# A change to a kernel

A Trainium2 kernel in raw Bass. Each change is traced through the code before it is run; then its result is given, and at the end why.

## The inputs

From the reference program:

~~~python
D_MODEL = 2048
BATCH = 1
SEQ = 256
DEPTH = 1
MIX_WIDTH = D_MODEL
ATTN_WIDTH = MIX_WIDTH // 2
CONV_WIDTH = MIX_WIDTH - ATTN_WIDTH
N_HEADS = 8
HEAD_DIM = ATTN_WIDTH // N_HEADS
QK_DIM = HEAD_DIM // 2
CONV_K = 3
D_FF = ((8 * D_MODEL + 3 * 256 - 1) // (3 * 256)) * 256
N_BUCKETS = 32
MAX_DISTANCE = 128
Q_BLOCK = 128
NORM_EPS = 1e-6
SUBLN_EPS = 1e-5
IN_COLS = 3 * ATTN_WIDTH + 3 * CONV_WIDTH
N_META = 16
HEAD_DIM_2 = 64
RWKV_HEADS = 16
RWKV_WIDTH = RWKV_HEADS * HEAD_DIM_2
FOX_HEADS = 16
FOX_WIDTH = FOX_HEADS * HEAD_DIM_2
DECAY_LORA = 96
AAA_LORA = 96
GATE_LORA = 256
D_FF_2 = -(-8 * D_MODEL // (3 * 256)) * 256
RMS_EPS = 1e-6
GN_EPS = 64e-5
ATTN_SCALE = HEAD_DIM_2 ** -0.5
RWKV_SPLITS = (RWKV_WIDTH, 2 * RWKV_WIDTH, 3 * RWKV_WIDTH,
               3 * RWKV_WIDTH + DECAY_LORA, 3 * RWKV_WIDTH + DECAY_LORA + AAA_LORA)
RWKV_COLS = 3 * RWKV_WIDTH + DECAY_LORA + AAA_LORA + GATE_LORA
FOX_SPLITS = (FOX_WIDTH, 2 * FOX_WIDTH, 3 * FOX_WIDTH)
def setup_inputs(seed=0):
    out = dict(first_inputs(seed))
    for name, value in second_inputs(seed + 1).items():
        if name != "x":
            out[name + "_2"] = value
    return out
def setup_inputs(seed=0):
    import zlib
    import numpy as np
    out = dict(_drawn_inputs(seed))
    spreads = {}
    factors = {'lambda_q1': 3.548,
     'lambda_q2': 56.63,
     'norm1_g_2': 2.999,
     'rwkv_w2_2': 8.0,
     'rwkv_a0_2': 7.363,
     'rwkv_k_k_2': 64.0,
     'rwkv_k_a_2': 5.288,
     'rwkv_gn_w_2': 30.381,
     'rwkv_gn_b_2': 64.0,
     'fox_q_norm_g_2': 8.0,
     'fox_k_norm_g_2': 8.0,
     'norm2_g_2': 8.0}
    for name, (base, spread) in spreads.items():
        noise = np.random.default_rng([zlib.crc32(name.encode()), seed]).standard_normal(out[name].shape)
        drawn = base * np.exp(spread * noise) if base else spread * noise
        out[name] = __import__('jax').numpy.asarray(drawn.astype(out[name].dtype))
    for name, factor in factors.items():
        out[name] = (out[name] * factor).astype(out[name].dtype)
    return out
~~~

## The kernel

This version passes the check below. Parts that the changes do not touch are left out, as marked.

~~~python
import math
from contextlib import ExitStack
import numpy as np
import concourse.bass as bass
from concourse import mybir
P = 128
D = 2048
SEQ = 256
META = 16
TOK = META + SEQ
KT = D // P
FF = 5632
# ... lines 13 to 110 left out
def transformer_pair_kernel(nc, a, out, table_at):
    ctx = ExitStack()
    with ctx:
        sb = lambda name, shape, dt=F32: ctx.enter_context(nc.sbuf_tensor(name, shape, dt))
# ... lines 115 to 125 left out
        rstd = sb("rstd", [P, TOK])
# ... lines 127 to 134 left out
        arena = sb("arena", [P, ARENA])
# ... lines 136 to 146 left out
        G_PRE, G_POST, G_FPRE, G_FPOST, G_CONV, W_CONV, G_SUBLN = 0, 16, 32, 48, 64, 72, 96
# ... lines 148 to 153 left out
        X = slice(META, TOK)
        def cols(w, kt0, col, step, width=UNIT_C):
            v = w.rearrange("(k p) n -> p k n", p=P)
            def src(i):
                c = bass.ds(col + step * i, width) if step else slice(col, col + width)
# ... lines 159 to 536 left out
        def take_tiles(lin, i, g, dst, op1=None):
            for m in range(4):
                wait_tile(lin, i, g, m)
                nc.vector.tensor_tensor(dst(m), psum[:, first_bank(lin, i, g) + m, 0:SEQ], rstd[:, X],
                                        ALU.mult).then_inc(acc_free, 1)
        def ffn_evac(lin, q):
            n = lin.iters * q
            def evac(i, g):
                if g == 0:
                    take_tiles(lin, i, 0, lambda m: gate_n[:, m])
                else:
                    take_tiles(lin, i, 1, lambda m: up_n[:, m])
                    nc.vector.wait_ge(silu_done, n + i + 1)
                    nc.vector.wait_ge(acc_free, lin.t0 + 8 * i + 8)
                    nc.vector.tensor_tensor(hid[:, bass.ds(4 * i, 4), :], gate_s, up_n, ALU.mult) \
                        .then_inc(hid_done, 1)
            return evac
        def ffn_silu(lin, q):
            def silu(i):
                nc.scalar.wait_ge(acc_free, lin.t0 + 8 * i + 4)
                nc.scalar.activation(gate_s, gate_n, ACT.Silu).then_inc(silu_done, 1)
            return {5: silu}
        SQ = area(14400, KT, TOK)
        sq_done, sums_done, mean_done, var_done, inv_done, rstd_done = (
            sem(n) for n in ("sq_done", "sums_done", "mean_done", "var_done", "inv_done", "rstd_done"))
        NORM = {n: q for q, n in enumerate(("pre", "fpre", "n1", "n2"))}
        sum_sq = sb("sum_sq", [P, TOK])
        def norm_inv(name, tok, bank=4):
            n = tok.stop - tok.start
            def f():
                nc.vector.wait_ge(mean_done, NORM[name] + 1)
                nc.vector.tensor_scalar(inv[:, tok], psum[:, bank, 0:n], 1.0 / D, RMS_EPS,
                                        ALU.mult, ALU.add).then_inc(var_done, 1)
                nc.vector.wait_ge(var_done, NORM[name] + 1)
                nc.vector.reciprocal(inv[:, tok], inv[:, tok]).then_inc(inv_done, 1)
            return f
        def norm_rstd(name, tok):
            def f():
                nc.scalar.wait_ge(inv_done, NORM[name] + 1)
                nc.scalar.activation(rstd[:, tok], inv[:, tok], ACT.Sqrt).then_inc(rstd_done, 1)
            return f
        ACT_BASE, LO_BASE, at, at_lo = {}, {}, 0, 0
        for n in ("w_in", "w_out", "ffn", "down", "rkv", "branch", "w_o", "ffn2", "down2"):
            ACT_BASE[n], LO_BASE[n] = at, at_lo
            at += L[n].iters if n.startswith("down") else KT
            at_lo += L[n].iters if n.startswith("down") else KT
        PREV = {"ffn": "w_out", "w_o": "branch", "ffn2": "w_o"}
        def parts_free(name, k):
            if name in PREV:
                nc.scalar.wait_ge(unit_used, L[PREV[name]].u1 - 3 + k // 4)
            elif name == "rkv":
                nc.scalar.wait_ge(unit_used, L["down"].u1)
            elif name == "branch":
                last = side_count(L["gates"], L["gates"].u1 - 1)
                if k < 12:
                    nc.scalar.wait_ge(side_used, 3 * last + k // 4 + 1)
                else:
                    nc.scalar.wait_ge(unit_used, L["gates"].u1)
        def part_hi(name, src, k, tok, gain=None):
            if k % 4 == 0:
                parts_free(name, k)
            nc.scalar.activation(act_hi[:, k, tok], src, ACT.Copy,
                                 scale=1.0 if gain is None else gain).then_inc(act_hi_ready, 1)
        def part_lo(name, src, k, tok, gain=None):
            nc.vector.wait_ge(act_hi_ready, ACT_BASE[name] + k + 1)
            hi = act_hi[:, k, tok].bitcast(F32)
            if gain is None:
                nc.vector.tensor_tensor(act_lo[:, k, tok], src, hi, ALU.subtract) \
                    .then_inc(act_lo_ready, 1)
            else:
                nc.vector.scalar_tensor_tensor(out=act_lo[:, k, tok], in0=src, scalar=gain, in1=hi,
                                               op0=ALU.mult, op1=ALU.subtract) \
                    .then_inc(act_lo_ready, 1)
        def parts_wait(name, units=4):
            def hook(s):
                return lambda: nc.tensor.wait_ge(act_lo_ready, LO_BASE[name] + 4 * (s + 1))
            return {s: [hook(s)] for s in range(units)}
        def both(*hooks):
            out = {}
            for h in hooks:
                for s, fs in h.items():
                    out.setdefault(s, []).extend(fs)
            return out
        f_out = area(0, KT, SEQ)
        f_sq = area(KT * SEQ, KT, SEQ)
        f_gain = area(2 * KT * SEQ, KT, SEQ)
# ... lines 623 to 632 stand in the diff
                self.squares, self.parts = (SQ, n_part) if squares is None else (squares, parts)
            def group_square(self, g):
                nc.scalar.activation(self.squares[:, 4 * g:4 * g + 4, 0:self.tok.stop - self.tok.start],
                                     res[:, 4 * g:4 * g + 4, self.tok], ACT.Square).then_inc(group_sq, 1)
            def group_part(self, g):
                n, v = self.tok.stop - self.tok.start, nc.vector
                v.wait_ge(group_sq, 4 * self.nth + g + 1)
                one, two = self.squares[:, 4 * g:4 * g + 2, 0:n], self.squares[:, 4 * g + 2:4 * g + 4, 0:n]
                v.tensor_tensor(one, one, two, ALU.add).then_inc(group_half, 1)
                v.wait_ge(group_half, 4 * self.nth + g + 1)
                v.tensor_tensor(self.parts[:, g, 0:n], one[:, 0], one[:, 1], ALU.add).then_inc(group_sum, 1)
            def group_mean(self):
                n = self.tok.stop - self.tok.start
                for g in range(4):
                    nc.tensor.wait_ge(group_sum, 4 * self.nth + g + 1)
                    mm = nc.tensor.matmul(psum[:, self.bank, 0:n], ones[:, :], self.parts[:, g, 0:n],
                                          start=g == 0, stop=g == 3)
                mm.then_inc(mean_done, 1)
        class Post(GroupNorm):
            def __init__(self, q, lin, gain, nxt, gain_next, tok, norm):
                GroupNorm.__init__(self, q + 1, tok, bank=NORM_BANK)
                self.q, self.t0, self.gain = q, lin.t1 - KT, gain
                self.nxt, self.gain_next, self.tok, self.norm = nxt, gain_next, tok, norm
            def square(self, g):
                nc.scalar.wait_ge(acc_free, self.t0 + 4 * g + 4)
                nc.scalar.activation(f_sq[:, 4 * g:4 * g + 4], f_out[:, 4 * g:4 * g + 4],
                                     ACT.Square).then_inc(post_sq, 1)
            def by_gain(self, g):
                for k in range(4 * g, 4 * g + 4):
                    ins = nc.scalar.activation(f_gain[:, k], f_out[:, k], ACT.Copy, scale=self.gain(k))
                ins.then_inc(post_gain, 1)
            def square_last(self):
                for k in range(12, KT):
                    nc.scalar.wait_ge(acc_free, self.t0 + k + 1)
                    nc.scalar.activation(f_sq[:, k], f_out[:, k], ACT.Square).then_inc(post_sq, 1)
            def sqrt_table(self):
                nc.scalar.activation(half_a0[:, 0:1], lam[:, 7:8], ACT.Sqrt)
            def part(self, g):
                v, n = nc.vector, 2 * self.q + g + 1
                v.wait_ge(post_sq, 7 * self.q + g + 1)
                one, two = f_sq[:, 4 * g:4 * g + 2], f_sq[:, 4 * g + 2:4 * g + 4]
                v.tensor_tensor(one, one, two, ALU.add).then_inc(post_half, 1)
                v.wait_ge(post_half, n)
                v.tensor_tensor(f_part[:, g], one[:, 0], one[:, 1], ALU.add).then_inc(post_part, 1)
            def mean_part(self, g):
                nc.tensor.wait_ge(post_part, 2 * self.q + g + 1)
                nc.tensor.matmul(psum[:, POST_BANK[self.q], 0:SEQ], ones[:, :], f_part[:, g],
                                 start=g == 0, stop=False, skip_group_check=True)
            def mean_last(self):
                for k in range(8, KT):
                    nc.tensor.wait_ge(post_sq, 7 * self.q + (3 if k < 12 else k - 8))
                    mm = nc.tensor.matmul(psum[:, POST_BANK[self.q], 0:SEQ], ones[:, :], f_sq[:, k],
                                          start=False, stop=k == KT - 1, skip_group_check=True)
                mm.then_inc(post_mean, 1)
            def std(self):
                nc.scalar.wait_ge(post_mean, self.q + 1)
                nc.scalar.activation(inv[:, X], psum[:, POST_BANK[self.q], 0:SEQ], ACT.Sqrt,
                                     scale=1.0 / D, bias=lam[:, 7:8]).then_inc(post_std, 1)
            def rstd(self):
# ... lines 692 to 704 stand in the diff
                for k in range(5):
# ... lines 706 to 719 stand in the diff
                for k in range(4 * g, 4 * g + 4):
                    nc.scalar.wait_ge(post_added, 7 * self.q + min(k + 1, g + 4))
                    part_hi(self.nxt, res[:, k, self.tok], k, self.tok, self.gain_next(k))
            def lo(self, g):
                for k in range(4 * g, 4 * g + 4):
                    part_lo(self.nxt, res[:, k, self.tok], k, self.tok, self.gain_next(k))
            def act_first(self):
                self.square_last()
                self.std()
                unit_hi(L[self.nxt], 0, 1)
                self.hi(0)
            def act_hooks(self, rstd_at):
                return {1: [lambda: self.by_gain(3), lambda: self.hi(1), lambda: self.group_square(0)],
                        3: [lambda: self.hi(2), lambda: self.group_square(1)],
                        4: [lambda: self.hi(3), lambda: self.group_square(2), lambda: self.group_square(3)],
                        rstd_at: [norm_rstd(self.norm, self.tok)]}
            def dve_hooks(self):
                return {0: [self.rstd, self.add_first],
                        1: [lambda: self.add(1)],
                        2: [lambda: self.lo(1), lambda: self.add(2)],
                        3: [lambda: self.lo(2), lambda: self.group_part(0), lambda: self.add(3)],
                        4: [lambda: self.lo(3)] + [lambda g=g: self.group_part(g) for g in (1, 2, 3)]}
            def norm_inv(self):
                norm_inv(self.norm, self.tok, NORM_BANK)()
                nc.vector.wait_ge(rstd_done, NORM[self.norm] + 1)
            def bank_wait(self):
                return {NORM_BANK: (var_done, NORM[self.norm] + 1)}
        def copy_tiles(lin, i, g, dst):
            for m in range(4):
                wait_tile(lin, i, g, m)
                nc.vector.tensor_copy(dst(m), psum[:, m, 0:SEQ]).then_inc(acc_free, 1)
        x_in = area(0, 2, D)
        meta_in = area(2 * D, D)
        line_tab = area(3 * D, 2, SEQ + P - 1)
        rows_in = area(3 * D + 800, 2, P)
        bias_in = area(3 * D + 800 + 256, HEADS)
        s_x = [sem(f"x_loaded{g}") for g in range(4)]
        s_meta, s_ident, s_tab, s_line, s_lam = (
            sem(n) for n in ("meta_loaded", "ident_loaded", "tables_loaded", "line_tables_loaded",
                             "lambda_loaded"))
        s_rows = [sem("rows_loaded0"), sem("rows_loaded1")]
        cleared = sem("cleared")
        x_of = lambda g: [("x", k) for k in range(4 * g, 4 * g + 4)]
        line_of = lambda n: [("line", 2 * n), ("line", 2 * n + 1)]
        start_pe = Order(sem("start_pe"), x_of(0) + ["vec0"] + x_of(1) + x_of(2) + x_of(3) + ["vec1"]
                         + [("line", h) for h in range(HEADS)])
        start_act = Order(sem("start_act"), [("x", k) for k in range(1, KT, 2)]
                          + ["exp_lambda"])
        start_dve = Order(sem("start_dve"), x_of(0)[::2] + ["vec"] + x_of(1)[::2] + x_of(2)[::2]
                          + x_of(3)[::2] + ["vec1", "l_mul", "l_sum", "subln"]
                          + line_of(0) + line_of(1) + ["lambda"] + line_of(2) + line_of(3))
        lines_out, bias_loaded = sem("lines_out"), [sem("bias_loaded0"), sem("bias_loaded1")]
        ROWS = ([("norm_mix_pre", 0, G_PRE), ("norm_mix_post", 0, G_POST), ("norm_ffn_pre", 0, G_FPRE),
                 ("norm_ffn_post", 0, G_FPOST), ("conv_norm_gain", 0, G_CONV), ("conv_w", 0, W_CONV),
                 ("subln_gain", 0, G_SUBLN)]
                + [("norm1_g_2", 1, G_N1), ("norm2_g_2", 1, G_N2), ("rwkv_a0_2", 1, V_A0),
                   ("rwkv_k_k_2", 1, V_KK), ("rwkv_k_a_2", 1, V_KA), ("rwkv_r_k_2", 1, V_RK),
                   ("rwkv_gn_w_2", 1, V_GNW), ("rwkv_gn_b_2", 1, V_GNB)])
        def start_sp():
            sp = nc.sync
            sp.dma_start(meta_in[0:META], a["meta_tokens_2"]).then_inc(s_meta, 16)
            sp.dma_start(tab[:, 0:P], a["tables"][:, 0:P]).then_inc(s_ident, 16)
            x = a["x"][0].rearrange("(t p) d -> p t d", p=P)
            def quarter(g):
                c = slice(512 * g, 512 * g + 512)
                sp.dma_start(x_in[:, :, c], x[:, :, c]).then_inc(s_x[g], 16)
            lin = L["w_in"]
            quarter(0)
            quarter(1)
            for u in range(4):
                sp.dma_start(w_raw[:, u], lin.units[u](0)).then_inc(raw_ready[u], 16)
                if u == 0:
                    quarter(2)
                    quarter(3)
        def rows_load(eng, group):
            eng.wait_ge(cleared, 1)
            n = 0
            for name, g, r in ROWS:
                if g != group:
                    continue
# ... lines 800 to 827 left out
        def start_sp_late():
# ... lines 829 to 833 left out
            for n, name in enumerate(("lambda_q1", "lambda_k1", "lambda_q2", "lambda_k2")):
                sp.dma_start(lam_in[:, n, :], a[name].broadcast_to([P, QK])).then_inc(s_lam, 16)
        lines = area(3 * D + 800 + 256 + 8, HEADS, SEQ + P - 1)
        def start_pe_x(g):
# ... lines 838 to 842 left out
            for m in range(4):
# ... lines 844 to 847 left out
                c = slice(k * P, (k + 1) * P)
# ... lines 849 to 861 left out
        def start_pe_lines(n):
# ... lines 863 to 867 left out
            for h in (2 * n, 2 * n + 1):
                if h >= 2:
                    pe.wait_ge(*start_dve.after(("line", h - 2)))
                pe.matmul(psum[:, 6 + h % 2, 0:SEQ + P - 1],
                          bias_in[0:BUCKETS, h:h + 1].broadcast_to([BUCKETS, P]),
# ... lines 873 to 962 left out
        def mixer_pe(side):
# ... lines 964 to 973 left out
            for i in range(H + 1):
                if i < H:
# ... lines 976 to 979 left out
                    for b in range(2):
                        for c in range(2):
                            r = slice(c * QK, (c + 1) * QK)
# ... lines 983 to 988 left out
                if i > 0:
# ... lines 990 to 1002 left out
                    hc = slice(h * P, (h + 1) * P)
# ... lines 1004 to 1015 left out
            for h in range(H):
                if h >= 4:
                    pe.wait_ge(*at_dve.after(("a", h - 4)))
                pe.matmul(psum[:, 2 + h % 4, 0:SEQ], ident[0:H, h:h + 1].broadcast_to([H, P]),
# ... lines 1020 to 1030 left out
        def mixer_act(side):
# ... lines 1032 to 1038 left out
            for i in range(H + 1):
                if i < H:
# ... lines 1041 to 1043 left out
                    for r in range(4):
                        b, c = divmod(r, 2)
                        n = P * (b + 1)
                        col = slice(2 * P * b + c * n, 2 * P * b + (c + 1) * n)
# ... lines 1048 to 1081 left out
            s.activation(rstd[:, X], inv[:, X], ACT.Sqrt).then_inc(*at_act.did("crstd"))
# ... lines 1083 to 1086 left out
        def mixer_dve(side):
            v = nc.vector
            side(6)
            for i in range(H + 1):
                if i < H:
# ... lines 1092 to 1102 left out
                    b1 = bias[:, i % 2].unsqueeze(1)
                    v.scalar_tensor_tensor(out=s0, in0=p0, scalar=QK ** -0.5,
                                           in1=b1[:, :, P:SEQ].broadcast_to([P, 2, P]),
                                           op0=ALU.mult, op1=ALU.add).then_inc(*at_dve.did(("s0", i)))
                    v.scalar_tensor_tensor(out=s1, in0=p1, scalar=QK ** -0.5,
                                           in1=b1.broadcast_to([P, 2, SEQ]),
# ... lines 1109 to 1174 left out
            for j in range(CT + 3):
                if j < CT:
                    v.scalar_tensor_tensor(out=hc_t[:, j], in0=gb_t[:, j], scalar=va(G_CONV + j),
                                           in1=rstd[:, X], op0=ALU.mult, op1=ALU.mult) \
# ... lines 1179 to 1181 left out
        def conv_evac(t):
# ... lines 1183 to 1185 left out
            nc.vector.tensor_tensor(dst, psum[:, SIDE_BANK + t % 2, 0:SEQ], rstd[:, X], ALU.mult) \
# ... lines 1187 to 1191 left out
        def mixer_pool():
# ... lines 1193 to 1207 left out
            w2 = vec[:, 0, W_CONV + 2 * CT:W_CONV + 3 * CT].unsqueeze(2).broadcast_to([P, CT, SEQ])
            g.tensor_tensor(gc_t, hc_t, w2, ALU.mult).then_inc(*at_pool.did("y"))
            for n in range(CT // 2):
                c = slice(2 * n, 2 * n + 2)
# ... lines 1212 to 1235 left out
        ALL = slice(0, TOK)
        PIECES = [slice(0, META), slice(META, META + P), slice(META + P, TOK)]
        BLOCK2_IN = ("rkv", lambda k: vb(G_N1 + k), ALL)
        def take(lin, i, g, dst, tok, widths=(P,) * 4):
            n = tok.stop - tok.start
            for m in range(4):
                wait_tile(lin, i, g, m)
                w = widths[m]
                nc.vector.tensor_tensor(dst(m)[0:w], psum[0:w, first_bank(lin, i, g) + m, 0:n],
                                        rstd[0:w, tok], ALU.mult) \
# ... lines 1246 to 1255 left out
        mh = [slice(32 * h, 32 * h + META) for h in range(2)]
# ... lines 1257 to 1269 left out
        inv_m = [inv_m_all[:, n] for n in range(6)]
        state, state_h = place(RHD), place(RHD)
        xs, us = (diff[:, 1, n * P:(n + 1) * P].rearrange("p (h v) -> p h v", h=2) for n in range(2))
        ys = shift[:, 0:SEQ]
        to_mid, from_mid = place(2), place(2)
        assert at0 <= ARENA, at0
        y_sq = gm.rearrange("p q (a t) -> p (q a) t", a=2)
        rows_kk = small2[0:LANES, 0]
        def zt(n):
            return z[:, n, 1:ZP]
        lora_w = (LORA, LORA, P, P)
        loaded_w2 = [sem("lora_slices0"), sem("lora_slices1")]
        fox_bias_loaded = sem("fox_bias_loaded")
        rw_dve_steps = ["zero", "om"] + [("z", n) for n in range(24)] + ["ones_row"]
        rw_dve_steps += [("z", n) for n in range(24, 28)] + ["gm_zero", "kkvar", "kkinv"]
        heads = range(2)
        INV_DVE = [("gram", 0), ("n8", 0), ("nt8", 0), ("gram", 1), "gram0", ("n8", 1), ("nt8", 1),
                   ("p2t", 0), ("ip2", 0), ("int8", 0), ("int8", 1), ("p2t", 1), ("ip2", 1),
                   ("less", 0), ("less", 1), ("nm16", 0), ("nm16", 1), ("ip4", 0), ("ip4", 1)]
        INV_ACT = ["p2", "r1t", "r"]
        for m in (16, 32, 64):
            INV_ACT += [f"p{m}", f"r{m}"]
            INV_DVE += [(n, h) for n in ["rt" if m == 16 else f"rt{m // 2}", f"nm{2 * m}"][:1 + (m < 64)]
                        for h in heads]
        INV_DVE += [(n, h) for n in ("rt64", "r128") for h in heads]
        INV_ACT = [(n, h) for n in INV_ACT + ["p128"] for h in heads]
        for j in range(8):
            rw_dve_steps += [(n, j) for n in ["ld", "a", "t1", "kf", "kkn", "rk", "b", "bh", "kh", "ah", "rh",
                                              "bv"] + INV_DVE
                             + ["x0", "u0", "s0", "sh1", "x1", "u1", "sd", "s1", "sh2", "x2", "u2",
                                "ys", "yc"]]
        rw_dve_steps += ["yvar", "yinv"]
        for j in range(8):
            rw_dve_steps += [("y1", j), ("y2", j), ("y3", j)]
        rw_act_steps = [("zm", n) for n in range(27)] + [("kksq", 0), ("kksq", 1), ("zm", 27)]
        rw_act_steps += [("kksq", j) for j in range(2, 8)] + ["tanh", "sigm"]
        rw_act_steps += ["kkr"]
        for j in range(8):
            rw_act_steps += [(n, j) for n in ["ld", "a", "exp", "toks"] + INV_ACT]
        rw_act_steps += ["ysq", "yr"]
        rw_pe_steps = ["kksum"]
        PE_INV = ["p2", "p4", "r"]
        for m in (16, 32, 64, 128):
            PE_INV += [f"p{m}", f"d{m}"]
        PE_INV = [(n, h) for n in PE_INV for h in heads]
        rw_pe_steps += [("logits", 0), ("kkspread", 0)]
        for j in range(8):
            rw_pe_steps += [(n, j) for n in ["sums", "bonus", "toks", "gram"] + PE_INV
                            + ["x0", "u0", "s0", "x1", "u1", "y1s1", "x2", "u2", "y2"]]
            rw_pe_steps += [(n, j + 1) for n in ("logits", "kkspread") if j < 7] + [("yc", j)]
        rw_pe_steps += ["ysum"] + [("out", j) for j in range(8)]
        rd, ra, rp = (Order(sem(n), s) for n, s in (("rwkv_dve", rw_dve_steps), ("rwkv_act", rw_act_steps),
                                                    ("rwkv_pe", rw_pe_steps)))
        fox_dram = nc.dram_tensor("fox_rows", [24, P, TOK], F32, kind="Internal").ap()
        spilled = [sem(f"spilled{n}") for n in range(4)]
        fox_loaded = sem("fox_loaded")
        fox_stage = [sum_sq[:, :], inv[:, :], z[:, 26, 1:ZP], z[:, 27, 1:ZP]]
        def fox_evac(t):
            v = nc.vector
            if t in (2, 3):
                v.wait_ge(*ra.after("sigm"))
            if t >= 4:
                v.wait_ge(spilled[t % 4], 16 * (t // 4))
            v.tensor_tensor(fox_stage[t % 4], psum[:, SIDE_BANK + t % 2, 0:TOK], rstd[:, :], ALU.mult) \
                .then_inc(acc_free, 1)
        def rwkv_pool():
            g = nc.gpsimd
            w2, a2, g2, w0 = a["rwkv_w2_2"][0], a["rwkv_a2_2"][0], a["rwkv_g2_2"][0], a["rwkv_w0_2"]
            def slices(j):
                b, c = j % 2, slice(j * P, (j + 1) * P)
                if j >= 2:
                    g.wait_ge(*rp.after(("logits", j - 2)))
                g.dma_start(w2s[0:LORA, b], w2[:, c]).then_inc(loaded_w2[b], 16)
                g.dma_start(w2s[LORA:LORA + 1, b], w0[:, c]).then_inc(loaded_w2[b], 16)
                g.dma_start(a2s[0:LORA, b], a2[:, c]).then_inc(loaded_w2[b], 16)
            def gate_slices(j):
                b, c = j % 2, slice(j * P, (j + 1) * P)
                if j >= 2:
                    g.wait_ge(*rp.after(("out", j - 2)))
                g.dma_start(g2s[:, b].rearrange("p (c n) -> p c n", c=2),
# ... lines 1350 to 1356 stand in the diff
            n = 2
            for t in range(24):
                while n < 8 and 8 * (t + 1) > PRO_SLOTS + STEP_SLOTS * (n - 2):
                    slices(n)
                    n += 1
                g.wait_ge(acc_free, L["fox"].t0 + t + 1)
                g.dma_start(fox_dram[t], fox_stage[t % 4]).then_inc(spilled[t % 4], 16)
            while n < 8:
                slices(n)
                n += 1
            for j in range(2, 8):
                gate_slices(j)
        flk = small2[:, 0]
        loaded_g2 = [sem("g2_slices0"), sem("g2_slices1")]
        def sl(n, q, meta):
            if meta:
                return inv_m[n]
            return inv_s[n][:, q, :]
        def ps(bank, q, meta):
            if meta:
                return psum[0:PAIR, 4 + bank, 2 * P:2 * P + PAIR]
            return psum[:, 4 * (q // 2) + bank, (q % 2) * P:(q % 2 + 1) * P]
        PRO_SLOTS, STEP_SLOTS = 20, 31
        def rwkv_pe(side):
            pe = nc.tensor
            for j in range(8):
                side(2)
                pe.wait_ge(*ra.after(("kksq", j)))
                mm = pe.matmul(psum[0:LANES, 0, 0:TOK], T["half_to_row"][:, 14 - 2 * j:30 - 2 * j],
                               diff[:, j % 2], start=j == 0, stop=j == 7)
                if j == 7:
                    mm.then_inc(*rp.did("kksum"))
                else:
                    mm.then_inc(kk_used, 1)
            def front(j):
                b = j % 2
                pe.wait_ge(loaded_w2[b], 48 * (j // 2 + 1))
                if j == 0:
                    pe.wait_ge(*ra.after("tanh"))
                    pe.wait_ge(*rd.after("kkvar"))
                    pe.wait_ge(*rd.after(("z", 25)))
                for n, t in enumerate(PIECES):
                    rows = t.stop - t.start
                    pe.matmul(psum[0:rows, 0, n * P:(n + 1) * P], tw[0:LORA + 1, t], w2s[0:LORA + 1, b],
                              start=True, stop=True)
                pe.matmul(psum[:, 1, 0:TOK], a2s[0:LORA, b], z[0:LORA, 25, 1:ZP], start=True, stop=True) \
                    .then_inc(*rp.did(("logits", j)))
                if j == 0:
                    side(4)
                    pe.wait_ge(*ra.after("kkr"))
                for h in range(2):
                    mm = pe.matmul(psum[h * RHD:(h + 1) * RHD, 2, 0:TOK],
                                   ident[0:LANES, 2 * j + h:2 * j + h + 1].broadcast_to([LANES, RHD]),
                                   rows_kk, start=True, stop=True)
                mm.then_inc(*rp.did(("kkspread", j)))
            front(0)
            for j in range(8):
                side(3)
                pe.wait_ge(*rd.after(("ld", j)))
                for n, t in enumerate(PIECES):
                    rows = t.stop - t.start
                    tb = T["sums_meta" if n == 0 else "sums"]
                    lhs = ld[0:rows, n, :]
                    pe.matmul(psum[:, 4, t], lhs, tb[0:rows, 0:rows], start=True, stop=True)
                    mm = pe.matmul(psum[:, 3, t], lhs, tb[0:rows, rows:2 * rows], start=True, stop=True)
                mm.then_inc(*rp.did(("sums", j)))
                side(2)
                pe.wait_ge(*rd.after(("rk", j)))
                pe.matmul(psum[:, 0, 0:TOK], T["head_sum"], diff[:, 0], start=True, stop=True) \
                    .then_inc(*rp.did(("bonus", j)))
                side(2)
                pe.wait_ge(*rd.after(("kh", j)))
                c1 = PIECES[1]
                for n, src in enumerate((bh[:, c1], kh[:, c1], zt(16 + j)[:, c1], zt(16 + j)[:, PIECES[2]])):
                    pe.transpose(psum[:, 1, n * P:(n + 1) * P], src, ident)
                hs = [slice(h * RHD, (h + 1) * RHD) for h in range(2)]
                for n, src in enumerate((bh[:, 0:META], kh[:, 0:META], zt(16 + j)[:, 0:META])):
                    for h in range(2):
                        mm = pe.matmul(psum[mh[h], 2, n * RHD:(n + 1) * RHD], src[hs[h]],
                                       ident[hs[h], hs[h]], start=True, stop=True)
# ... lines 1437 to 1440 left out
                for c in range(2):
                    t0, t1 = META + c * P, META + c * P + 64
                    for n, src in enumerate((bh, kh)):
# ... lines 1444 to 1447 left out
                        for h, r in enumerate(hs):
                            pe.matmul(o[h][64:P].rearrange("p a (b t) -> p a b t", b=2), src[r, t1:t1 + 64],
                                      ar[r, :, t1:t1 + 64].unsqueeze(2).broadcast_to([RHD, 2, 2, 64]),
# ... lines 1451 to 1575 left out
            for j in range(8):
# ... lines 1577 to 1580 left out
                for h in range(2):
                    pe.matmul(psum[h * RHD:(h + 1) * RHD, 2 + b, 0:SEQ],
                              ident[0:LANES, 2 * j + h:2 * j + h + 1].broadcast_to([LANES, RHD]),
# ... lines 1584 to 1593 left out
        def shifted(n):
# ... lines 1595 to 1600 left out
            nc.scalar.activation(shifts[n % 3][0:rows], z[0:rows, n, 0:TOK], ACT.Copy,
                                 scale=vec[0:rows, 1, MU_RKV + n:MU_RKV + n + 1]) \
# ... lines 1603 to 1625 left out
        def rwkv_act(side):
            s = nc.scalar
            def square(j):
                if j >= 2:
                    s.wait_ge(kk_used, j - 1)
                s.activation(diff[:, j % 2], zt(8 + j), ACT.Square, scale=vb(V_KK + j)) \
# ... lines 1632 to 1647 left out
            for j in range(8):
                PEA = lambda n: rp.after((n, j))
                s.wait_ge(*PEA("logits"))
                s.activation(ld[0:META, 0], psum[0:META, 0, 0:P], ACT.Tanh, scale=0.5)
                s.activation(ld[:, 1:3], psum[:, 0, P:3 * P].rearrange("p (a b) -> p a b", a=2),
                             ACT.Tanh, scale=0.5).then_inc(*ra.did(("ld", j)))
                s.activation(a_t, psum[:, 1, 0:TOK], ACT.Tanh, scale=0.5, bias=half_a0[:, j:j + 1]) \
# ... lines 1655 to 1659 left out
                s.activation(einv, psum[:, 4, 0:TOK], ACT.Exp, scale=-1.0)
                s.activation(to_mid, psum[:, 3, META:META + P + 1:P], ACT.Exp, scale=-1.0)
# ... lines 1662 to 1715 left out
        def rwkv_dve(side):
# ... lines 1717 to 1732 left out
            for j in range(8):
# ... lines 1734 to 1770 left out
                def gram_mask(n, h):
                    return v.tensor_tensor(gm[:, 2 * h:2 * h + 2, 2 * P * n:2 * P * (n + 1)],
                                           psum[:, 2 * n + h, :].rearrange("p (c t) -> p c t", c=2),
                                           mask.unsqueeze(1).broadcast_to([P, 2, 2 * P]), ALU.mult)
                PEA = lambda n: rp.after((n, j))
                def both_sizes(h, meta=True):
                    hc = slice(2 * h, 2 * h + 2)
                    yield (lambda n: inv_s[n][:, hc],
                           lambda bank: psum[:, 4 * h + bank, 0:2 * P].rearrange("p (q t) -> p q t", q=2),
                           gm[:, hc, 0:P], lambda t: t.unsqueeze(1).broadcast_to([P, 2, P]))
# ... lines 1781 to 1791 left out
                for h in heads:
                    gram_mask(0, h).then_inc(*D_(("gram", h)))
                    if h:
                        for n in heads:
                            ins = v.tensor_tensor(gm0[mh[n], :, mh[n]],
                                                  psum[mh[n], 4, 0:2 * META].rearrange("p (n t) -> p n t", n=2),
                                                  mask[mh[n], mh[n]].unsqueeze(1).broadcast_to([META, 2, META]),
# ... lines 1799 to 1926 left out
        fr = slice(32, 32 + LANES)
# ... lines 1928 to 1940 left out
        qk_rows = (slice(0, LANES), slice(32, 32 + LANES))
        def fox_dve_f():
            v = nc.vector
            v.tensor_tensor(flk[fr], psum[fr, 4, 0:TOK], rstd[fr, :], ALU.mult).then_inc(*fd.did("f1"))
# ... lines 1945 to 1959 left out
        def fox_dve(side):
# ... lines 1961 to 1964 left out
            v.tensor_copy(lft[0:META, 0:1], psum[0:META, 1, 0:LANES].unsqueeze(1))
# ... lines 1966 to 1987 left out
            for j in range(9):
                D_ = lambda n: fd.did((n, j))
                if j < 8:
                    v.wait_ge(*fp.after(("spread", j)))
                    hs = [slice(h * RHD, (h + 1) * RHD) for h in range(2)]
# ... lines 1993 to 2051 left out
        def fox_act_f():
            s = nc.scalar
            s.wait_ge(*fd.after("fabs"))
            s.activation(fl2[fr], fl2[fr], ACT.Exp, scale=-1.0).then_inc(*fa.did("fexp"))
# ... lines 2056 to 2107 left out
        def fox_pe(side):
# ... lines 2109 to 2129 left out
            for j in range(8):
                for n, rows in enumerate((slice(0, 32), qk_rows[1])):
# ... lines 2132 to 2138 left out
            for j in range(9):
                if j < 8:
                    for n, rows in enumerate(qk_rows):
                        for h in range(2):
                            lane = rows.start + 2 * j + h
                            mm = pe.matmul(psum[h * RHD:(h + 1) * RHD, n, 0:TOK],
                                           ident[rows, lane:lane + 1].broadcast_to([LANES, RHD]),
# ... lines 2146 to 2188 left out
                hs = [slice(h * RHD, (h + 1) * RHD) for h in range(2)]
# ... lines 2190 to 2219 left out
        def gates_evac(t):
# ... lines 2221 to 2228 left out
            v.tensor_tensor(gate_tiles[t], psum[:, SIDE_BANK + t % 2:SIDE_BANK + t % 2 + 1, 0:SEQ],
                            rstd[:, X].unsqueeze(1), ALU.mult).then_inc(acc_free, 1)
# ... lines 2231 to 2282 left out
        def end_sp():
            for g in range(4):
                c = slice(512 * g, 512 * g + 512)
# ... lines 2286 to 2295 left out
        posts = [Post(0, L["w_out"], lambda k: va(G_POST + k), "ffn", lambda k: va(G_FPRE + k), X, "fpre"),
# ... lines 2297 to 2316 left out
        def _(pe):
# ... lines 2318 to 2324 left out
            p = posts[0]
# ... lines 2326 to 2331 left out
            p = posts[1]
# ... lines 2333 to 2350 left out
        def _(act):
# ... lines 2352 to 2357 left out
            p = posts[0]
# ... lines 2359 to 2364 left out
            p = posts[1]
# ... lines 2366 to 2402 left out
        def _(v):
# ... lines 2404 to 2413 left out
                 4: [lambda: pre.group_part(3), norm_inv("pre", X), start_dve_vec1]},
                {(1, n + 1): [lambda n=n: start_dve_lines(n)] for n in range(4)}),
                       ahead=lambda: sides.append(ready_beside(side_dve((L["conv"], conv_evac)))))
            mixer_dve(sides[0])
            p = posts[0]
            stream_dve(L["w_out"], lambda i, g: copy_tiles(
                L["w_out"], i, g, lambda m: f_out[:, 4 * i + m]),
                {(g + 1, 2): [lambda g=g: p.part(g)] for g in range(2)}, made=2,
                ahead=lambda: unit_lo(L["ffn"], 0, 0))
            evac = ffn_evac(L["ffn"], 0)
            def ffn_take(i, g):
                if isinstance(i, int) and i == 0 and g == 0:
                    posts[0].norm_inv()
                evac(i, g)
            stream_dve(L["ffn"], ffn_take, p.dve_hooks(), made=1,
                       ahead=down_ahead(L["down"], ACT_BASE["down"]))
            p = posts[1]
            def last_step(s):
                if s > 1:
                    down_copy(L["down"], s - 2)
            down_dve(L["down"], ACT_BASE["down"], last_step)
            p.part(0)
            down_copy(L["down"], 2)
            p.part(1)
            unit_lo(L["rkv"], 0, 0)
            down_copy(L["down"], 3)
            def to_z(first, widths=(P,) * 4):
                def evac(i, g):
                    if first == 0 and isinstance(i, int) and i == 0:
                        posts[1].norm_inv()
                    take(L["lora" if first else "rkv"], i, g,
                         lambda m: z[:, bass.ds(first + 4 * i + m, 1), 1:ZP], ALL, widths)
                return evac
            stream_dve(L["rkv"], to_z(0), both(p.dve_hooks(), {(1, 0): [lerp_ready]}, all_lerps(lerp, 3)), made=1, ahead=lambda: unit_lo(L["lora"], 0, 0))
            stream_dve(L["lora"], to_z(24, lora_w), lerps(lerp, 6, 3), made=1,
                       ahead=lambda: sides.append(ready_beside(side_dve((L["fox"], fox_evac),
                                                                        (L["gates"], gates_evac)))))
            fox_dve_f()
            rwkv_dve(sides[1])
            fox_dve(sides[1])
            unit_lo(L["branch"], 0, 1)
            for k in range(8, KT):
                part_lo("branch", y_src(k), k, X)
            def parts_of_w_o():
                unit_lo(L["w_o"], 0, 0)
                for k in range(8):
                    part_lo("w_o", merged[:, k], k, X)
            stream_dve(L["branch"], branch_evac, made=2, ahead=parts_of_w_o)
            unit_lo(L["w_o"], 0, 1)
            for k in range(8, KT):
                part_lo("w_o", merged[:, k], k, X)
            def parts_of_ffn2():
                unit_lo(L["ffn2"], 0, 0)
                for k in range(8):
                    part_lo("ffn2", res[:, k, X], k, X, vb(G_N2 + k))
            stream_dve(L["w_o"], add_evac, {(g + 1, 3): [lambda g=g: last_norm.group_part(g)] for g in range(3)},
                       made=2, ahead=parts_of_ffn2)
            unit_lo(L["ffn2"], 0, 1)
            for k in range(8, KT):
                part_lo("ffn2", res[:, k, X], k, X, vb(G_N2 + k))
            evac2 = ffn_evac(L["ffn2"], 1)
            def ffn2_take(i, g):
                if isinstance(i, int) and i == 0 and g == 0:
                    norm_inv("n2", X, LAST_MEAN)()
                    v.wait_ge(rstd_done, NORM["n2"] + 1)
                evac2(i, g)
            stream_dve(L["ffn2"], ffn2_take, {2: [lambda: last_norm.group_part(3)]}, made=2,
                       ahead=down_ahead(L["down2"], ACT_BASE["down2"]))
            def last_step2(s):
                if s > 1:
                    down2_add(s - 2)
                if s == 3:
                    end_copy(0, 1)
            down_dve(L["down2"], ACT_BASE["down2"], last_step2)
            down2_add(2)
            end_copy(1, 1)
            down2_add(3)
            end_copy(2, 1)
            end_copy(3, 1)
        @block.gpsimd
# ... lines 2494 to 2502 stand in the diff
_INS = ["x", "w_in", "w_out", "lambda_q1", "lambda_k1", "lambda_q2", "lambda_k2", "subln_gain",
        "conv_w", "conv_norm_gain", "rel_bias", "w_gate", "w_up", "w_down", "norm_mix_pre",
        "norm_mix_post", "norm_ffn_pre", "norm_ffn_post", "meta_tokens_2", "norm1_g_2", "w_in_2",
        "rwkv_mu_2", "rwkv_w0_2", "rwkv_w2_2", "rwkv_a0_2", "rwkv_a2_2", "rwkv_g2_2", "rwkv_k_k_2",
        "rwkv_k_a_2", "rwkv_r_k_2", "rwkv_gn_w_2", "rwkv_gn_b_2", "fox_q_norm_g_2", "fox_k_norm_g_2",
        "fox_f_bias_2", "w_branch_a_2", "w_branch_b_2", "w_o_2", "norm2_g_2", "w_gate_up_2",
        "w_down_2"]
def kernel(**inputs):
    import numpy as _np
    import concourse.bacc as _bacc
    from concourse import mybir as _mybir
    from concourse.bass_utils import run_bass_kernel_spmd as _run
    nc = _bacc.Bacc("TRN2", target_bir_lowering=False, num_devices=1)
    n_tab = max(e for n, (b, e) in _AT.items() if n not in ("bucket_hot", "line_mask"))
    arrays = {name: _np.ascontiguousarray(inputs[name]) for name in _INS}
    arrays["tables"] = _np.ascontiguousarray(_TABLES[:, :n_tab])
    arrays["line_tables"] = _np.ascontiguousarray(_TABLES[:, n_tab:])
    a = {name: nc.dram_tensor(name, v.shape, _mybir.dt.from_np(v.dtype), kind="ExternalInput").ap()
         for name, v in arrays.items()}
    out = nc.dram_tensor("out", (1, SEQ, D), _mybir.dt.float32, kind="ExternalOutput").ap()
    transformer_pair_kernel(nc, a, out, _AT)
    return _run(nc, [arrays], core_ids=[0]).results[0]["out"]
~~~

## The check

Each version is built for the chip and then run in the instruction-level simulator with its race detector on. The run must end, and the outputs must be finite and agree with the reference within bounds. A version can fail by a data race, a semaphore race, a deadlock, NaN or inf, wrong values, a read of memory that it has not written, or a refusal by the build. The simulator fills memory that was never written with NaN and refuses most reads of bytes that still belong to an earlier tile. The race detector takes semaphore waits and drains, with what follows from them, as order. Queue order serves between TensorE's matmuls and transposes, except in the row-tile case below; on another engine it does not order a compute instruction's write after an earlier compute instruction's read, whatever the distance. It also counts as data races, when nothing orders them, two engines on one PSUM bank and 32-partition quadrant, reads included; two matmuls from different row tiles of one tiling mode into one bank and quadrant; and two Pool instructions in which different Q7 cores both read or both write the same 16 partitions, the cores being counted from each operand's start partition. A wait on an engine's compute instruction covers its earlier compute instructions. Most reads of SBUF or PSUM bytes last written under another tensor's name are refused, padding included.

## Change 1, to the kernel above

~~~diff
--- before.py
+++ after.py
@@ -623,10 +623,10 @@
         f_part = area(3 * KT * SEQ, 2, SEQ)
         n_part = area(3 * KT * SEQ + 3 * SEQ, 4, TOK)
         POST_BANK, NORM_BANK = (4, 0), 3
-        (post_sq, post_half, post_part, post_mean, post_std, post_rstd, post_gain, post_scaled, post_pooled,
+        (post_sq, post_half, post_part, post_mean, post_std, post_rstd, post_gain, post_scaled,
          post_added, group_sq, group_half, group_sum) = (sem(n) for n in (
              "post_sq", "post_half", "post_part", "post_mean", "post_std", "post_rstd", "post_gain",
-             "post_scaled", "post_pooled", "post_added", "group_sq", "group_half", "group_sum"))
+             "post_scaled", "post_added", "group_sq", "group_half", "group_sum"))
         class GroupNorm:
             def __init__(self, nth, tok, squares=None, parts=None, bank=4):
                 self.nth, self.tok, self.bank = nth, tok, bank
@@ -692,13 +692,6 @@
                 nc.vector.wait_ge(post_std, self.q + 1)
                 nc.vector.reciprocal(rstd[:, X], inv[:, X]).then_inc(post_rstd, 1)
                 nc.vector.wait_ge(post_rstd, self.q + 1)
-            def scale(self, g):
-                p, c = nc.gpsimd, slice(4 * g, 4 * g + 4)
-                p.wait_ge(post_rstd, self.q + 1)
-                p.wait_ge(post_gain, 4 * self.q + g + 1)
-                p.tensor_tensor(f_gain[:, c], f_gain[:, c],
-                                rstd[:, X].unsqueeze(1).broadcast_to([P, 4, SEQ]), ALU.mult) \
-                    .then_inc(post_pooled, 1)
             def add_first(self):
                 v = nc.vector
                 v.wait_ge(post_gain, 4 * self.q + 1)
@@ -706,14 +699,18 @@
                     if k < 4:
                         v.tensor_tensor(f_gain[:, k], f_gain[:, k], rstd[:, X], ALU.mult) \
                             .then_inc(post_scaled, 1)
-                        v.wait_ge(post_scaled, 4 * self.q + k + 1)
+                        v.wait_ge(post_scaled, 7 * self.q + k + 1)
                         v.tensor_tensor(res[:, k, X], res[:, k, X], f_gain[:, k], ALU.add) \
                             .then_inc(post_added, 1)
                     if k > 0:
                         part_lo(self.nxt, res[:, k - 1, self.tok], k - 1, self.tok, self.gain_next(k - 1))
             def add(self, g):
                 v, c = nc.vector, slice(4 * g, 4 * g + 4)
-                v.wait_ge(post_pooled, 3 * self.q + g)
+                v.wait_ge(post_gain, 4 * self.q + g + 1)
+                v.tensor_tensor(f_gain[:, c], f_gain[:, c],
+                                rstd[:, X].unsqueeze(1).broadcast_to([P, 4, SEQ]), ALU.mult) \
+                    .then_inc(post_scaled, 1)
+                v.wait_ge(post_scaled, 7 * self.q + g + 4)
                 v.tensor_tensor(res[:, c, X], res[:, c, X], f_gain[:, c], ALU.add) \
                     .then_inc(post_added, 1)
             def hi(self, g):
@@ -1350,7 +1347,7 @@
                             g2[:, c].rearrange("(c p) n -> p c n", p=P)).then_inc(loaded_g2[b], 16)
             g.dma_start(f_bias[32:32 + LANES, :], a["fox_f_bias_2"].rearrange("a h -> h a")) \
                 .then_inc(fox_bias_loaded, 16)
-            g.wait_ge(post_added, 8)
+            g.wait_ge(post_added, 14)
             for j in range(2):
                 slices(j)
                 gate_slices(j)
@@ -2494,9 +2491,6 @@
         def _(pool):
             rows_load(pool, 1)
             mixer_pool()
-            for p in posts:
-                for g in (1, 2, 3):
-                    p.scale(g)
             rwkv_pool()
             fox_pool()
 _TABLES, _AT = constants()
~~~

### Trace

1. The diff in order.
- Hunk 1 drops the semaphore `post_pooled` from the tuple and from the name list. Both then hold 13 names.
- Hunk 2 deletes `scale(g)`. This was the Pool multiply of `f_gain[:, c]` by `rstd[:, X]`, behind waits on `post_rstd` and `post_gain`, with an increment of `post_pooled`.
- Hunk 3 changes the wait in `add_first` from `4 * q + k + 1` to `7 * q + k + 1` on `post_scaled`. `add(g)` now waits on `post_gain`, does the multiply on VectorE, increments `post_scaled`, and waits for `7 * q + g + 4`.
- Hunk 4 raises Pool's `post_added` wait in `rwkv_pool` from 8 to 14.
- Hunk 5 removes the Pool loop over `posts` and g = 1, 2, 3.

2. Names. The old tuple has 14 targets: the eight `post_sq` to `post_scaled`, then `post_pooled`, `post_added`, and `group_sq`, `group_half`, `group_sum`. That makes 8 + 1 + 1 + 3 = 13, so the count in step 1 was off: 13 before and 12 after. The string list also falls from 13 to 12, in the same order. No printed line still uses `post_pooled` or `scale(`.

3. Counts of `post_scaled`. In `add_first`, k runs 0 to 4 and only k < 4 increments, giving four. `add(1)`, `add(2)` and `add(3)` add one each, giving seven for each Post.
- q = 0: `add_first` waits for 1, 2, 3, 4, and the adds wait for 5, 6, 7.
- q = 1: the waits are 8, 9, 10, 11, then 12, 13, 14.
Each wait asks for exactly the increments issued so far, including the instruction just before it. All increments come from VectorE in program order, so no other increment can satisfy a wait early. A leftover base of 4 at q = 1 would have passed early; the diff changes it to 7.

4. Counts of `post_added`. Each Post still gives 4 + 3 = 7, so `hi` with `7 * q + min(k + 1, g + 4)` keeps its meaning: for g = 1, k = 4 it is 5, and for g = 3, k = 15 it is 7. The total is 14, so Pool's wait for 14 is reachable and is met by `add(3)` of q = 1.

5. Inputs of the new multiply. `f_gain[:, c]` is written by ScalarE in `by_gain(g)`, whose last activation carries the `post_gain` increment. Groups 0 to 3 of q give 4q + 1 to 4q + 4. `add(g)` waits for `4 * q + g + 1`: 2, 3, 4 and then 6, 7, 8. ScalarE is strict FIFO and a wait on an instruction covers its earlier ones, so all four columns are there. `rstd[:, X]` is written by VectorE's reciprocal, and `rstd()` ends in `wait_ge(post_rstd, q + 1)`, which precedes `add_first` at hook 0. The Trainium skill's page on VectorE says the DRAIN does not make a same-engine read-after-write safe; these waits supply the order, and `wait_ge(post_scaled, 7q + g + 4)` supplies it between the multiply and the add.

6. Operand legality. Both inputs and the output are fp32 SBUF tensors on 128 partitions starting at partition 0. The shapes are [P, 4, 256] against `rstd` broadcast to [P, 4, 256]. The output is the exact same range as in0, so the in-place form has no shifted overlap. VectorE accepts this, and `add_first` does the same per column.

7. Could `rstd` be overwritten while the new VectorE multiply reads it? The next writer is ScalarE's `norm_rstd`, behind `inv_done`. That increment comes from `norm_inv` on VectorE, issued from the take of i = 0, g = 0. It needs `mean_done`, which needs the group parts of hook 4, issued after `add(3)` of hook 3. Besides, `add(3)` waits for its multiply to complete before going on, so the read of `rstd` is finished there.

8. Could `f_gain` be rewritten early? At q = 1 ScalarE's `by_gain` writes it again. In q = 0 ScalarE waits in `hi(3)` for `post_added` 7, which covers the last add and its multiply. The Pool access that once needed separate ordering is gone.

9. Deadlock. Does VectorE wait for something that now depends on itself? Formerly `add(g)` waited on Pool, which waited on `post_rstd` and `post_gain`; now VectorE waits on `post_gain` directly. Even the latest group matches: `by_gain(3)` is in ScalarE's hook 1 and `add(3)` in VectorE's hook 3. ScalarE's `hi(1)`, after `by_gain(3)`, needs `post_added` 5 from `add(1)`, which needs only `post_gain` 2. Earlier `by_gain` calls sit in lines left out, but the old path required the same values.

10. Pool with the later threshold. The wait for 14 is met at hook 3 of the rkv stream. The weight slices are first needed by `front(0)` through `loaded_w2`, and the spills by `fox_evac` from t = 4 on, with z stages and later; these follow the rkv and lora streams on VectorE. `add(3)` of q = 1 comes before all of them, and no printed line ahead of it waits on Pool's rwkv work. No cycle appears.

11. What the removed loop ordered for Pool. It kept `rwkv_pool` behind `post_gain` 8 and `post_rstd` 2. After the change, `slices` and `gate_slices` sit behind `post_added` 14, which covers every read of `f_gain`, the `post_gain` 8 wait and the reciprocal. A threshold of 8 would have let the DMAs in while `add(1..3)` still used `f_gain`, if these overlap; 14 closes that.

12. One DMA precedes the wait: `g.dma_start(f_bias[32:32 + LANES, :], ...)`. It can now be issued right after `mixer_pool`, during block 1, instead of after the scale of q = 1. Is `f_bias` a view of something live then? Its declaration is left out. The printed code names no alias, and its consumer waits on `fox_bias_loaded`. This stays the main uncertainty.

13. What the removed wait ordered for VectorE. `wait_ge(post_pooled, 1)` also covered all of `mixer_pool`. Reuse of mixer buffers now rests on waits against `at_pool` steps. Those in the conv part are mostly left out, yet the conv results that Pool makes are consumed before w_out ends. Nothing printed shows a gap.

14. Weighing. The counts, both same-engine dependences, the overwrites and the raised Pool threshold all close. The riskiest new access is the VectorE multiply in place on `f_gain[:, c]`, closed by `v.wait_ge(post_gain, 4 * self.q + g + 1)` before it and `v.wait_ge(post_scaled, 7 * self.q + g + 4)` after it. The remaining doubt is a data race through the earlier `f_bias` DMA or through lost mixer ordering. The forecast is a pass.

Verdict before the run: it passes the check (chance of passing: 83 in 100).

### Result

The version passed the check.

## Why change 1 passed

A near version failed with a data race:

~~~text
RaceCondition: Single-core race (core 0)
WRITE(arena) without proper synchronization with prior op READ(arena) which is DVE instruction #877, but this WRITE is only synchronized with DVE instructions through #875. The current op is SDMA packets on SWDGE queue 0 (qPoolDynamic) engines 0,1,2,3,4,5,6,7,8,9,10,11,12,13,14,15 (#33 on engine 0).
Prior Instruction I-19707 : DVE TensorTensor wait:S[post_scaled]>=9 out=[dt.float32@res_set+288:[[4352, 128], [1, 256]]] in=[dt.float32@res_set+288:[[4352, 128], [1, 256]], dt.float32@arena_set+8448:[[19504, 128], [1, 256]]] op=AluOpType.add  update:S[post_added]++1
[cut]
~~~

From that version to this one:

~~~diff
--- before.py
+++ after.py
@@ -1348,5 +1348,5 @@
             g.dma_start(f_bias[32:32 + LANES, :], a["fox_f_bias_2"].rearrange("a h -> h a")) \
                 .then_inc(fox_bias_loaded, 16)
-            g.wait_ge(post_added, 8)
+            g.wait_ge(post_added, 14)
             for j in range(2):
                 slices(j)
~~~

The easiest break was removing Pool's `scale` calls. In the old kernel, Pool's last one waited for `post_gain` 8. That comes from `by_gain(3)` of q = 1, which ScalarE issues in hook 1, likely after `act_first` (the call is left out). There `hi(0)` waits for `post_added` 8, 9, 10, 11. So Pool was indirectly behind all four `add_first` adds, although `g.wait_ge(post_added, 8)` names only the first.

With the loop gone, that line stands alone. The near version kept 8 and raced. The message's `S[post_scaled]>=9` is 7 + 1 + 1, the add for k = 1 of q = 1. Its arena offset 8448 is 8192 + 256, `f_gain[:, 1]`. Its increment brings `post_added` to 9, so a wait for 8 leaves it uncovered. The writer is a qPoolDynamic DMA, likely one of the weight loads after the wait.

Each Post adds 4 + 3 = 7, so `g.wait_ge(post_added, 14)` covers every add. Each add follows the multiply it waits for through `post_scaled`, so the new VectorE multiplies are covered too. The rule, that semaphore waits and what follows from them count as order, comes from the check's description; the message shows it applied.

The trace in hindsight. The forecast was right. Step 11 decided it: 14 puts the weight DMAs behind every read of `f_gain`. It listed the lost waits for `post_gain` 8 and `post_rstd` 2 but did not follow the first to `hi(0)` and `post_added` 11. It also pointed at `add(1..3)`, while the message names an `add_first` add.

Step 1 is false: "Both then hold 13 names"; both then hold 12. Step 2 is false at "The old tuple has 14 targets"; it had 13, which its own sum gives.

Steps 12 and 13 rested on left-out lines (where `f_bias` lies, the mixer's waits), and step 13 partly on a guess. The pass settles both doubts for the simulator only; a chip run is not run.

To carry over. When work is moved off an engine and its waits go with it, follow each removed wait through the other engines' earlier waits, and check that the threshold left before the next arena-writing DMA covers the last reader by itself.
